# A change to a kernel

A Trainium2 kernel in raw Bass for eight cores. Each change is traced through the code before it is run; then its result is given, and at the end why.

## The reference

~~~python
import jax, jax.numpy as jnp
from jax import lax
import numpy as np
D_MODEL = 1024
BATCH = 8
SEQ = 2048
DEPTH = 1
DEC_BATCH = 128
DEC_SEQ = 8
PAST_LEN = 16384
PAGE_SIZE = 128
MIX_DIM = D_MODEL
CONV_DIM = MIX_DIM // 2
CONV_HEADS = 8
CONV_W = 3
POOL_DIM = MIX_DIM - CONV_DIM
POOL_WINDOWS = (2, 4, 8, 16)
POOL_GROUPS = len(POOL_WINDOWS)
POOL_GDIM = POOL_DIM // POOL_GROUPS
POOL_HIST = max(POOL_WINDOWS) - 1
IN_DIM = 3 * CONV_DIM + POOL_DIM
D_FF = 2816
EPS = 1e-6
kernel_name = "hybrid_conv_pool_macaron_decode_step"
def rmsnorm(x, g):
    xf = x.astype(jnp.float32)
    inv = lax.rsqrt(jnp.mean(xf * xf, axis=-1, keepdims=True) + EPS)
    return (xf * inv).astype(x.dtype) * g
def swiglu(h, w_gate, w_up, w_down):
    return (jax.nn.silu(h @ w_gate) * (h @ w_up)) @ w_down
def short_conv(u, hist, conv_w):
    T = u.shape[1]
    ext = jnp.concatenate([hist, u], axis=1)
    out = ext[:, 0:T] * conv_w[0]
    for k in range(1, CONV_W):
        out = out + ext[:, k:k + T] * conv_w[k]
    return out, ext[:, -(CONV_W - 1):]
def multi_scale_pool(p, hist, p0, pool_w, pool_scale):
    Bn, T, _ = p.shape
    ext = jnp.concatenate([hist, p], axis=1)
    extf = ext.astype(jnp.float32)
    cs = jnp.concatenate([jnp.zeros((Bn, 1, POOL_DIM), jnp.float32), jnp.cumsum(extf, axis=1)], axis=1)
    pos = p0 + jnp.arange(T, dtype=jnp.int32)
    outs = []
    for g, w in enumerate(POOL_WINDOWS):
        sl = slice(g * POOL_GDIM, (g + 1) * POOL_GDIM)
        wsum = cs[:, POOL_HIST + 1:POOL_HIST + 1 + T, sl] - cs[:, POOL_HIST + 1 - w:POOL_HIST + 1 - w + T, sl]
        cnt = jnp.minimum(pos + 1, w).astype(jnp.float32)[None, :, None]
        d = (wsum / cnt - extf[:, POOL_HIST:, sl]).astype(p.dtype)
        outs.append(jnp.einsum('btc,cd->btd', d, pool_w[g]))
    y = jnp.concatenate(outs, axis=-1) * pool_scale
    return y, ext[:, -POOL_HIST:]
def layer_step(x, conv_hist, pool_hist, p0,
               norm_ffn1, ffn1_gate, ffn1_up, ffn1_down,
               norm_mix, w_in, conv_w, pool_w, pool_scale, w_out,
               norm_ffn2, ffn2_gate, ffn2_up, ffn2_down, norm_final):
    x = x + 0.5 * swiglu(rmsnorm(x, norm_ffn1), ffn1_gate, ffn1_up, ffn1_down)
    h = rmsnorm(x, norm_mix)
    proj = h @ w_in
    gb = proj[..., 0:CONV_DIM]
    gc = proj[..., CONV_DIM:2 * CONV_DIM]
    u = proj[..., 2 * CONV_DIM:3 * CONV_DIM]
    p = proj[..., 3 * CONV_DIM:]
    conv_out, new_conv = short_conv(gc * u, conv_hist, conv_w)
    y_conv = gb * conv_out
    y_pool, new_pool = multi_scale_pool(p, pool_hist, p0, pool_w, pool_scale)
    x = x + jnp.concatenate([y_conv, y_pool], axis=-1) @ w_out
    x = x + 0.5 * swiglu(rmsnorm(x, norm_ffn2), ffn2_gate, ffn2_up, ffn2_down)
    return rmsnorm(x, norm_final), new_conv, new_pool
def setup_inputs(seed: int = 0) -> dict:
    key = jax.random.key(seed)
    ks = jax.random.split(key, 24)
    f = jnp.float32
    nrm = lambda k, shape, s: jax.random.normal(k, shape, f) * s
    return {
        "x_prompt": nrm(ks[0], (BATCH, SEQ, D_MODEL), 1.0),
        "x_sample": nrm(ks[1], (DEC_BATCH, DEC_SEQ, D_MODEL), 1.0),
        "state_conv": nrm(ks[2], (DEC_BATCH, CONV_W - 1, CONV_DIM), 0.5),
        "state_pool": nrm(ks[3], (DEC_BATCH, POOL_HIST, POOL_DIM), 1.0),
        "norm_ffn1": 1.0 + nrm(ks[4], (D_MODEL,), 0.05),
        "ffn1_gate": nrm(ks[5], (D_MODEL, D_FF), D_MODEL ** -0.5),
        "ffn1_up": nrm(ks[6], (D_MODEL, D_FF), D_MODEL ** -0.5),
        "ffn1_down": nrm(ks[7], (D_FF, D_MODEL), D_FF ** -0.5),
        "norm_mix": 1.0 + nrm(ks[8], (D_MODEL,), 0.05),
        "w_in": nrm(ks[9], (D_MODEL, IN_DIM), D_MODEL ** -0.5),
        "conv_w": nrm(ks[10], (CONV_W, CONV_DIM), CONV_W ** -0.5),
        "pool_w": nrm(ks[11], (POOL_GROUPS, POOL_GDIM, POOL_GDIM), POOL_GDIM ** -0.5),
        "pool_scale": 1.0 + nrm(ks[12], (POOL_DIM,), 0.05),
        "w_out": nrm(ks[13], (MIX_DIM, D_MODEL), MIX_DIM ** -0.5),
        "norm_ffn2": 1.0 + nrm(ks[14], (D_MODEL,), 0.05),
        "ffn2_gate": nrm(ks[15], (D_MODEL, D_FF), D_MODEL ** -0.5),
        "ffn2_up": nrm(ks[16], (D_MODEL, D_FF), D_MODEL ** -0.5),
        "ffn2_down": nrm(ks[17], (D_FF, D_MODEL), D_FF ** -0.5),
        "norm_final": 1.0 + nrm(ks[18], (D_MODEL,), 0.05),
    }
def reference(x_prompt, x_sample, state_conv, state_pool,
              norm_ffn1, ffn1_gate, ffn1_up, ffn1_down,
              norm_mix, w_in, conv_w, pool_w, pool_scale, w_out,
              norm_ffn2, ffn2_gate, ffn2_up, ffn2_down, norm_final):
    weights = (norm_ffn1, ffn1_gate, ffn1_up, ffn1_down,
               norm_mix, w_in, conv_w, pool_w, pool_scale, w_out,
               norm_ffn2, ffn2_gate, ffn2_up, ffn2_down, norm_final)
    hp, cp, pp = x_prompt, jnp.zeros((x_prompt.shape[0], CONV_W - 1, CONV_DIM), x_prompt.dtype), \
        jnp.zeros((x_prompt.shape[0], POOL_HIST, POOL_DIM), x_prompt.dtype)
    hs, cs_, ps = x_sample, state_conv.astype(x_sample.dtype), state_pool.astype(x_sample.dtype)
    for _ in range(DEPTH):
        hp, cp, pp = layer_step(hp, cp, pp, 0, *weights)
        hs, cs_, ps = layer_step(hs, cs_, ps, PAST_LEN, *weights)
    return (hp, hs, cp, pp, cs_, ps)
~~~

## The kernel

This version passes the check below. Parts that the changes do not touch are left out, as marked.

~~~python
import numpy as np
from collections import namedtuple
from contextlib import ExitStack
import concourse.bass as bass
import concourse.mybir as mybir
from concourse.bass_utils import run_bass_kernel_spmd
F32 = mybir.dt.float32
BF16 = mybir.dt.bfloat16
ALU = mybir.AluOpType
AF = mybir.ActivationFunctionType
NCORES = 8
D = 1024
DFF = 2816
KC = 8
TP = 2048
TS = 128
NTOK = TP + TS
NT = 17
SSEQ = 16
ST = 8
CONVD = 512
POOLD = 512
EPS = 1e-6
WINDOWS = (2, 4, 8, 16)
NPAIR = 11
STANDARD = frozenset(range(44))
BLOCKS = [[0], [1, 2], [3, 4], [5, 6], [7, 8], [9, 10]]
NHP = 2
MIX_ORDER = [0, 1, 2, 3, 4, 5, 6, 8, 7]
GU = namedtuple("GU", "n P jj tok0 N")
PR = namedtuple("PR", "n P mat m")
VV = namedtuple("VV", "P mat")
VC = namedtuple("VC", "P mat x")
MU = namedtuple("MU", "P x")
WC = namedtuple("WC", "P mat k")
TC = namedtuple("TC", "h k")
SG = namedtuple("SG", "n P")
DN = namedtuple("DN", "m blk tt dh")
DL = namedtuple("DL", "m blk i c0 N")
SQ = namedtuple("SQ", "n tt")
HP = namedtuple("HP", "n tt gi")
TR = namedtuple("TR", "n tt p")
FN = namedtuple("FN", "n tt")
FS = namedtuple("FS", "n tt")
WARM = namedtuple("WARM", "k")
PM = namedtuple("PM", "n g pr")
CV = namedtuple("CV", "n g i")
CA = namedtuple("CA", "n g i")
TB = namedtuple("TB", "n g i")
HL = namedtuple("HL", "n g i")
PX = namedtuple("PX", "n g pr")
HI = namedtuple("HI", "n g gi")
MP = namedtuple("MP", "n g pr")
CB = namedtuple("CB", "n g i")
PW = namedtuple("PW", "n g pr")
DT = namedtuple("DT", "n g gi")
WO = namedtuple("WO", "n g ti dh")
LW = namedtuple("LW", "P pch")
LM = namedtuple("LM", "what")
LD = namedtuple("LD", "what")
GB = namedtuple("GB", "k i")
def mix_tiles(g):
    return [16] if g == 8 else [2 * g, 2 * g + 1]
def spread(core, fill, lo, hi):
    out = []
    done = 0
    for i, c in enumerate(core):
        out.append(c)
        want = 0 if i < lo else len(fill) if i >= hi - 1 else (i - lo + 1) * len(fill) // (hi - lo)
        while done < want:
            out.append(fill[done])
            done += 1
    return out + fill[done:]
def pass_tiles(h):
    return list(range(8)) if h % 2 == 0 else list(range(8, 17))
class Plan:
    def __init__(self):
# ... lines 78 to 94 left out
        for h in (0, 1):
            self.half(h)
        self.n_prod1 = self.count.get(PR, 0)
        self.last_down(1)
        self.add((LD, "zero"))
# ... lines 100 to 102 left out
    def num(self, kind):
        self.count[kind] = self.count.get(kind, 0) + 1
        return self.count[kind] - 1
    def add(self, *us):
        for u in us:
            self.put(u)
    def put(self, u):
        kind = u[0]
        if kind in (VV, VC, MU, WC, TC, WARM, LW, LM, LD, GB):
            self.units.append(kind(*u[1:]))
            return
        if kind is PR:
            P, mat, m = u[1:]
            if m == 3:
                self.seq_of[P, mat] = len(self.seq_of)
            self.units.append(PR(self.num(PR), P, mat, m))
            self.prod_of[P, mat, m] = self.count[PR]
        elif kind is GU:
            self.units.append(GU(self.num(GU), *u[1:]))
# ... lines 122 to 129 left out
            for P in u[1]:
                self.down_of[P] = self.count[DN]
        elif kind in (SQ, FS):
            self.norm_of[u[1]] = self.num(SQ)
            self.units.append(kind(self.norm_of[u[1]], u[1]))
        elif kind in (HP, FN):
            self.units.append(kind(self.norm_of[u[1]], *u[1:]))
        elif kind is TR:
            p = None
            if u[2]:
                p, self.tr = self.tr, self.tr + 1
            self.units.append(TR(self.norm_of[u[1]], u[1], p))
        else:
            self.units.append(kind(self.num(kind), *u[1:]))
    def start(self):
        def gu(q, jj):
            return (GU, 0, jj, 256 * q, 256)
        def norm(tt):
            return (SQ, tt), (HP, tt, 0)
        self.add((GB, 0, 0), (WARM, 8), *norm(0), *norm(1))
        self.add((TR, 0, True), (TR, 1, True), (WARM, 2), *norm(2))
        self.add(gu(0, 0), (SQ, 3), (HP, 3, 0), (TR, 2, True))
        self.add(gu(0, 1), (TR, 3, True), *norm(4), (LW, 1, "g"))
        self.add(gu(1, 0), *norm(5), (TR, 4, True), (LW, 1, "u"))
        self.add(gu(1, 1), (TR, 5, True), *norm(6), (LW, 0, "d"))
        self.add(gu(2, 0), (TR, 6, True), *norm(7))
        self.add(gu(2, 1), (TR, 7, True), (LW, 2, "g"))
        self.add(gu(3, 0), gu(3, 1))
    def downs(self, h, pairs):
        blk = tuple(11 * h + p for p in pairs)
        return [(DN, blk, tt, dh) for tt in pass_tiles(h) for dh in range(2)]
    def strassen(self, P):
        core = [(PR, P, 0, 3), (PR, P, 0, 4), *self.tail, (PR, P, 0, 1), (PR, P, 0, 5), (VV, P, 0), (PR, P, 0, 2),
                (PR, P, 1, 3), (PR, P, 1, 4), (PR, P, 0, 6), (PR, P, 0, 7), (VC, P, 0, 22), (VC, P, 0, 11),
                (PR, P, 1, 1), (PR, P, 1, 5), (VV, P, 1), (MU, P, 12), (PR, P, 1, 2), (MU, P, 21)]
        self.tail = [(PR, P, 1, 6), (PR, P, 1, 7), (VC, P, 1, 22), (VC, P, 1, 11)]
        return core
    def standard(self, P, tok):
        core = [(GU, P, jj, tok + 512 * k, 512) for k in range(2) for jj in range(2)]
        core[1:1] = self.tail
        self.tail = []
        return core
    def half(self, h):
        B = NPAIR * h
        tok = 128 * pass_tiles(h)[0]
        for p in range(NPAIR):
            P = B + p
            if P in STANDARD:
                core = self.standard(P, tok) if P else []
            else:
                core = self.strassen(P)
            if h % 2:
                core.append((SG, P))
            downs = self.pending
            if p % 2 and p > 1:
                downs, self.pending = downs[:12], downs[12:]
            else:
                self.pending = []
            if P == 43:
                self.finish(downs + core)
                return
            if p == 0:
                n = len([u for u in core if u[0] is not SG])
                core = spread(core[:n], downs[:11], 0, n) + core[n:] + downs[11:]
            elif p > 1 and p % 2 == 0:
                if P in STANDARD:
                    core = downs + core
                else:
                    core = spread(core, downs, 0, core.index((PR, P, 1, 5)))
            else:
                lo = 4 if p > 1 else 0
                core = spread(core, downs, lo, len(core) - 1)
            sums = []
            if p == 0 and any(B + q not in STANDARD for q in range(NPAIR)):
                i = max([k for k, u in enumerate(core) if u[0] is GU] + [-1]) + 1
                j = max(i - 4, 0)
                core[j:i] = [(TC, h, k) for k in range(3)] + core[j:i] + [(TC, h, k) for k in range(3, 5 + h % 2)]
            if P + 1 not in STANDARD and p < 10:
                sums += [(WC, P + 1, mat, k) for k in (5, 2, 1, 7, 6) for mat in range(2)]
            if p == 0:
                core = spread(core, sums, len(core) // 2, len(core) + 1)
            else:
                core = spread(core, sums, 4, len(core) - 2)
            core = spread(core, self.steps(h, p), 4, len(core) - 4)
            if P + 2 <= 43 and P not in (20, 21):
                late = [(LW, P + 2, "g"), (LW, P + 2, "u")]
                if P == 0:
                    late = [late[1], (LW, 1, "d"), (LW, 2, "d")]
                if P in STANDARD:
                    core += late
                else:
                    core.insert(next(k for k, u in enumerate(core) if u[:4] == (PR, P, 0, 5)), late[0])
                    core.insert(next(k for k, u in enumerate(core) if u[:4] == (PR, P, 1, 1)) + 1, late[1])
            if P == 20:
                core.append((LM, "early"))
            elif P == 21:
                i = 2 if P in STANDARD else next(k for k, u in enumerate(core) if u[:4] == (PR, P, 0, 5))
                core[i:i] = [(LM, "i0"), (LM, "i1")]
                core += self.tail
                self.tail = []
                core += [(LM, "i3p")]
            self.add(*core)
            blk = [b for b in BLOCKS if b[-1] == p]
            if blk:
                self.pending = self.downs(h, blk[0]) + [(LW, B + q + 3, "d") for q in blk[0]
                                                        if B + q + 3 <= 43 and B + q + 3 not in (22, 23, 24)]
    def steps(self, h, p):
        out = []
        if h == 0 and 1 <= p <= 9:
            out = [(SQ, p + 7), (HP, p + 7, 0), (TR, p + 7, False)]
        elif h == 1 and 1 <= p <= 8:
            out = [(SQ, p - 1), (HP, p - 1, 1), (TR, p - 1, False)]
            if p == 1:
                out = [(GB, 1, 1), (LD, "gbc2")] + out
        elif h == 2 and p == 0:
            out = [(SQ, 15), (HP, 14, 0), (TR, 14, False), (HP, 15, 0), (TR, 15, False)]
        elif h == 3 and 1 <= p <= 8:
            out = [(FS, p - 1), (FN, p - 1)]
            if p == 1:
                out = [(GB, 3, 1)] + out
        return out
    def finish(self, core):
        gu = [u for u in core if u[0] is GU]
        i = core.index(gu[2])
        rest = [u for u in core[i:] if u[0] is GU]
        sg = [u for u in core if u[0] is SG]
        self.add(*core[:i], *sg)
        downs = [u for u in self.downs(3, BLOCKS[-1])]
        first = downs[0:8]
        self.add(rest[0], *first[0:4], rest[1])
        order = first[4:] + downs[8:16]
        later = []
        k = 0
# ... lines 263 to 274 left out
        for i, (c0, n) in enumerate(((0, 512), (512, 256), (768, 256))):
            self.add((DL, downs[0][1], i, c0, n))
    def last_down(self, h):
        core = self.pending
        self.pending = []
        self.add(*core)
    def conv(self, g, i):
        self.cv_of[g, i] = self.count.get(CV, 0)
        self.add((CV, g, i))
    def behind(self, g, i, *kinds):
        for kind in kinds:
            self.units.append(kind(self.cv_of[g, i], g, i))
    def halo(self, g, i):
        if g != 8:
            self.units.append(HL(4 * g + i, g, i))
    def pool_in(self, g, pr):
        self.pw_of[g, pr] = self.count.get(PW, 0)
        self.add((PW, g, pr))
    def pool_copy(self, g, pr):
        self.units.append(PX(self.pw_of[g, pr], g, pr))
    def mean(self, g, gi):
        n = self.num(DT)
        self.units.extend([DT(n, g, gi), HI(n, g, gi)])
    def maps(self, g):
        n = self.count.get(PM, 0)
        self.add((PM, g, 0), (PM, g, 1))
        self.units.extend([MP(n, g, 0), MP(n + 1, g, 1)])
        self.pm_of[g] = n + 2
    def out(self, g, ti, dh):
        self.add((WO, g, ti, dh))
        self.wo_of[g] = self.count[WO]
    def mixer(self):
        for k, g in enumerate(MIX_ORDER):
# ... lines 308 to 318 left out
            if k == 0:
                self.add((LM, "o"), (LD, "mixer_in"))
            if k and not final:
                self.pool_in(g, 0)
            self.behind(g, 0, CA, TB)
            if late:
                self.add((SQ, late[0]))
            if k and not final:
                self.pool_copy(g, 0)
            self.halo(g, 1)
            self.behind(g, 0, CB)
            if k and not final:
                self.pool_in(g, 1)
            self.conv(g, 1)
# ... lines 333 to 377 left out
            self.maps(g)
            if not final and MIX_ORDER[k + 1] != 8:
                self.halo(MIX_ORDER[k + 1], 0)
            if g == 8:
# ... lines 382 to 390 left out
def build_nc():
    nc = bass.Bass("TRN2", target_bir_lowering=False)
    def din(name, shape):
        return nc.dram_tensor(name, list(shape), F32, kind="ExternalInput").ap()
    def dout(name, shape):
        return nc.dram_tensor(name, list(shape), F32, kind="ExternalOutput").ap()
# ... lines 397 to 420 left out
    xres = nc.alloc_sbuf_tensor("xres", [128, NT, D], F32)
    hT = nc.alloc_sbuf_tensor("hT", [128, KC, NTOK], BF16)
    W = nc.alloc_sbuf_tensor("wts", [128, 24 * 1024], BF16)
    TX = nc.alloc_sbuf_tensor("tx", [128, 3072], F32)
    TXS = nc.alloc_sbuf_tensor("txs", [128, 512], F32)
    AT = nc.alloc_sbuf_tensor("at", [128, 3072], F32)
    aTs = nc.alloc_sbuf_tensor("ats", [128, 3, 2, 128], BF16)
    SCR = nc.alloc_sbuf_tensor("scr", [128, 4096], F32)
    hp = nc.alloc_sbuf_tensor("hp", [128, NHP, D], BF16)
    junk = nc.alloc_sbuf_tensor("junk", [128, D], BF16)
    gbc = nc.alloc_sbuf_tensor("gbc", [128, 2, D], F32)
    stt = nc.alloc_sbuf_tensor("stt", [128, 32], F32)
    nhalf = nc.alloc_sbuf_tensor("nhalf", [128, 1], F32)
    deps = nc.alloc_sbuf_tensor("deps_t", [128, 1], F32)
    cw = nc.alloc_sbuf_tensor("cw", [128, 16], F32)
    rc = nc.alloc_sbuf_tensor("rc", [128, 16], F32)
# ... lines 437 to 440 left out
    def sbuf(k):
        return SCR[:, 512 * k:512 * k + 512]
    def scratch(P, mat):
        k = 2 * (plan.seq_of[P, 0] // 2 % 2) if mat == 0 else 6
        return sbuf(k), sbuf(k + 1)
# ... lines 446 to 462 left out
    ps = [nc.alloc_psum_tensor("ps%d" % b, [128, 512], F32) for b in range(8)]
# ... lines 464 to 466 left out
    CELL = {("p", i): 10 + i for i in range(4)}
# ... lines 468 to 470 left out
    def cell(nm, i):
        return W[:, CELL[nm, i] * 1024:(CELL[nm, i] + 1) * 1024]
    def slot_no(P, mat):
        return (2 * P + mat) % 5 if P < 22 else (2 * (P - 23) + mat) % 5
    def w_base(P, mat):
        return (10 + 2 * mat) * 1024 if P == 22 else 3584 * slot_no(P, mat)
    def raw(P, mat):
        return W[:, w_base(P, mat):w_base(P, mat) + 2048].rearrange("p (j k f) -> p j k f", j=2, k=8)
    def blkw(P, mat, k):
        return W[:, w_base(P, mat) + 512 * k:w_base(P, mat) + 512 * (k + 1)]
    def wd(P):
        return W[:, 18432 + 2048 * (P % 3):18432 + 2048 * (P % 3 + 1)].rearrange("p (j d) -> p j d", j=2)
    W_OF = {1: 4, 2: 5, 3: 0, 4: 3, 5: 6, 6: 2, 7: 1}
    W_SUM = {1: (0, 3, ALU.add, 4), 2: (2, 3, ALU.add, 5), 5: (0, 1, ALU.add, 6), 6: (0, 2, ALU.subtract, 2),
             7: (3, 1, ALU.subtract, 1)}
    W_ORDER = (5, 2, 1, 7, 6)
    def tok_blk(h, k, half):
        t0 = 128 * pass_tiles(h)[0] + 512 * half
        return hT[:, 4 * k:4 * k + 4, t0:t0 + 512]
    def rhs_of(h, m):
        if m in (1, 6, 7):
            return tx[:, (1, 6, 7).index(m), :, :]
        return {2: tok_blk(h, 0, 0), 3: tok_blk(h, 0, 1), 4: tok_blk(h, 1, 0), 5: tok_blk(h, 1, 1)}[m]
    def stat(n, j):
        return stt[:, (n % 4) * 4 + j:(n % 4) * 4 + j + 1]
    def geom(g):
        if g == 8:
            return True, TP, TS, SSEQ, ST, 15
        return False, g * 256, 256, 1, 256, 16
    def v3(ap, s):
        return ap.rearrange("p (s t) -> p s t", s=s)
    def psh(h):
        return ps[h][:, 0:256]
    def p_ext(g, gi):
        if g == 8:
            return pexts[:, gi, :].rearrange("p (s e) -> p s e", s=SSEQ)
        return pext[:, gi, :].rearrange("p (s e) -> p s e", s=1)
    def v_ext(g, n, i):
        if g == 8:
            return vexts[:, i, :].rearrange("p (s e) -> p s e", s=SSEQ)
        return vext[:, n % 2, :].rearrange("p (s e) -> p s e", s=1)
    PB = (4, 7)
# ... lines 513 to 519 left out
    LASTMIX = plan.count[CV]
# ... lines 521 to 529 left out
    TC_NO = {}
# ... lines 531 to 533 left out
    WC_NO = {}
# ... lines 535 to 558 left out
    with ExitStack() as es:
        def sem(name):
            return es.enter_context(nc.semaphore(name))
# ... lines 562 to 570 left out
        v_tc, v_wc = sem("v_tc"), sem("v_wc")
# ... lines 572 to 575 left out
        p_w, p_wc = sem("p_w"), sem("p_wc")
# ... lines 577 to 613 left out
        def hp_slot(n):
            return hp[:, hp_no[n] % NHP, :]
        def wait_hp_free(e, n):
            k = hp_no[n] - NHP
            if k >= 0 and order_hp[k] in tr_unit:
                o = order_hp[k]
                if tr_unit[o].p is None:
                    e.wait_ge(q_tr[tr_wait[o][0]], tr_wait[o][1])
                else:
                    e.wait_ge(s_tr, tr_unit[o].p + 1)
        def wait_hT(e, n):
            if tr_unit[n].p is None:
                e.wait_ge(q_tr[tr_wait[n][0]], tr_wait[n][1])
            elif tr_unit[n].p % 2 == 0:
                e.wait_ge(a_tr, tr_unit[n].p // 2 + 1)
            else:
                e.wait_ge(v_tr, tr_unit[n].p // 2 + 1)
        def wait_used(e, P, mat):
            if mat == 2:
                e.wait_ge(s_down, plan.down_of[P])
            elif P in STANDARD:
                e.wait_ge((s_gate, s_up)[mat], plan.mul_of[P])
            else:
                e.wait_ge(s_prod, products[P, mat, 7])
            if mat < 2 and P in plan.sg_of:
                e.wait_ge(s_sample, plan.sg_of[P] + 1)
        def wait_raw(e, P, mat):
            if P == 0 and mat < 2:
                e.wait_ge(q_piece["gu"[mat], 0], 16)
                e.wait_ge(q_piece["gu"[mat], 1], 16)
            elif P == 22 and mat < 2:
                e.wait_ge(q_p22[mat], 16)
            elif mat == 2:
                e.wait_ge(q_wd[P % 3], 16 * loads_of[P, 2])
            else:
                e.wait_ge(q_ring[slot_no(P, mat)], 16 * loads_of[P, mat])
        @block.sync
        def _(e):
            def load_x(tt):
                e.dma_start(out=xres[:, tt, :], in_=xp[tt * 128:(tt + 1) * 128, :] if tt < 16 else xs[:, :]).then_inc(
                    q_x[tt], 16)
            def load_gbc(k, i, g_ap):
                e.dma_start(out=gbc[:, i, :], in_=g_ap.partition_broadcast(128)).then_inc(q_gbc[k], 16)
# ... lines 657 to 704 left out
        def _(e):
            def load(src, dst, done):
                e.dma_start(out=dst, in_=src.rearrange("j p f -> p j f")).then_inc(done, 16)
            def cells(c0, n):
                return W[:, c0 * 1024:(c0 + n) * 1024].rearrange("p (j f) -> p j f", j=n)
            def piece(pch, j):
                mat = "gu".index(pch)
                load(ffn_w[0][mat][j:j + 1], W[:, w_base(0, mat) + 1024 * j:w_base(0, mat) + 1024 * (j + 1)].rearrange(
                    "p (j f) -> p j f", j=1), q_piece[pch, j])
            def pair_load(P, mat):
                p = P % NPAIR
                src = ffn_w[P // 22][mat][2 * p:2 * p + 2]
                if mat == 2:
                    load(src, wd(P), q_wd[P % 3])
                else:
                    load(src, W[:, w_base(P, mat):w_base(P, mat) + 2048].rearrange("p (j f) -> p j f", j=2),
                         q_p22[mat] if P == 22 else q_ring[slot_no(P, mat)])
            def root(n):
                e.wait_ge(a_sq, n + 1)
                e.tensor_tensor(out=stat(n, 1), in0=stat(n, 0), in1=deps[:, :], op=ALU.add).then_inc(p_add, 1)
                e.wait_ge(p_add, n + 1)
                e.tensor_tensor(out=stat(n, 2), in0=stat(n, 1), in1=nhalf[:, :], op=ALU.pow).then_inc(p_root, 1)
            e.iota(iot[:, :], [[1, 128]], base=0, channel_multiplier=-1,
                   allow_small_or_imprecise_dtypes=True).then_inc(p_iota, 1)
            e.memset(nhalf[:, :], -0.5).then_inc(p_init, 1)
            e.memset(deps[:, :], float(D) * EPS).then_inc(p_init, 1)
            e.iota(rc[:, :], [[1, 16]], base=1, channel_multiplier=0,
                   allow_small_or_imprecise_dtypes=True).then_inc(p_init, 1)
            e.wait_ge(p_init, 3)
            root(0)
# ... lines 735 to 743 left out
            for u in units:
# ... lines 745 to 791 left out
                elif type(u) is WC and u.mat == 0:
                    a, b, op, o = W_SUM[u.k]
                    wait_raw(e, u.P, 0)
                    if u.k in (6, 7):
                        e.wait_ge(p_wc, WC_NO[u.P, 0, 2 if u.k == 6 else 5])
                    e.tensor_tensor(out=blkw(u.P, 0, o), in0=blkw(u.P, 0, a), in1=blkw(u.P, 0, b),
                                    op=op).then_inc(p_wc, 1)
                elif type(u) is PW:
                    sample, tok0, N, S, T, H = geom(u.g)
                    L = H + T
                    for gi in (2 * u.pr, 2 * u.pr + 1):
# ... lines 803 to 807 left out
                        if sums:
                            e.wait_ge(p_sum, sums)
                        lo, sh, k = 0, 1, 0
                        while 2 * sh < w:
                            e.tensor_tensor(out=bufs[k % 2][:, :, lo + sh:L], in0=cur[:, :, lo + sh:L],
                                            in1=cur[:, :, lo:L - sh], op=ALU.add).then_inc(p_sum, 1)
                            sums += 1
                            e.wait_ge(p_sum, sums)
                            cur = bufs[k % 2]
                            lo, sh, k = lo + sh, 2 * sh, k + 1
# ... lines 818 to 836 left out
        def _(e):
# ... lines 838 to 841 left out
            for u in units:
# ... lines 843 to 870 left out
                elif type(u) is PR and u.m in (3, 4):
                    q = plan.seq_of[u.P, u.mat]
                    S = q // 2
# ... lines 874 to 883 left out
                elif type(u) is PR and u.mat == 0 and u.m in (5, 2):
                    S = plan.seq_of[u.P, 0] // 2
# ... lines 886 to 889 left out
                    if standard_before:
                        e.wait_ge(v_mul, standard_before)
                    e.activation(out=sbuf(4 + x), in_=ps[x][:, :], func=AF.Silu).then_inc(a_s12, 1)
                    if x:
                        strassen_before = 2 * S + 2
# ... lines 895 to 899 left out
                elif type(u) is SG:
# ... lines 901 to 903 left out
                    if u.P >= 33:
                        e.wait_ge(s_out, plan.count[WO])
                    e.activation(out=sgs[:, :], in_=ps[4][:, 0:256], func=AF.Silu).then_inc(a_sam, 1)
                elif type(u) is HL:
                    n = plan.cv_of[u.g, u.i]
# ... lines 909 to 916 left out
                elif type(u) is CV:
                    N = geom(u.g)[2]
# ... lines 919 to 922 left out
                elif type(u) is TB:
# ... lines 924 to 934 left out
                    e.activation(out=v3(tb, S), in_=ve[:, :, 2:2 + T], func=AF.Copy,
                                 scale=cw[:, u.i * 3 + 2:u.i * 3 + 3]).then_inc(a_tb, 1)
                    if not sample:
                        e.activation(out=vhalo[:, u.i, :], in_=ve[:, 0, T:T + 2], func=AF.Copy).then_inc(a_keep, 1)
                elif type(u) is PX:
                    sample, tok0, N, S, T, H = geom(u.g)
                    e.wait_ge(s_pin, u.n + 1)
                    for gi in (2 * u.pr, 2 * u.pr + 1):
# ... lines 943 to 948 left out
                        c0 = (gi % 2) * 256
                        e.activation(out=p_ext(u.g, gi)[:, :, H:H + T], in_=v3(ps[PB[u.pr]][:, c0:c0 + N], S),
                                     func=AF.Copy).then_inc(a_pext, 1)
                elif type(u) is HI and u.g != 8:
# ... lines 953 to 955 left out
                elif type(u) is MP:
                    N = geom(u.g)[2]
# ... lines 958 to 961 left out
                    for gi in (2 * u.pr, 2 * u.pr + 1):
                        c0 = (gi % 2) * 256
                        e.activation(out=mixT[:, mb, 4 + gi, 0:N], in_=ps[PB[u.pr]][:, c0:c0 + N], func=AF.Copy,
                                     scale=cw[:, 12 + gi:13 + gi]).then_inc(a_map, 1)
                elif type(u) is DL:
# ... lines 967 to 979 left out
        def _(e):
# ... lines 981 to 988 left out
            def wait_aT(P):
                if P - 3 in plan.down_of:
                    e.wait_ge(s_down, plan.down_of[P - 3])
                if P in (22, 23, 24):
                    e.wait_ge(q_st[0], 16)
                    e.wait_ge(q_st[1], 16)
            for u in units:
# ... lines 996 to 999 left out
                elif type(u) is HP:
# ... lines 1001 to 1003 left out
                    e.scalar_tensor_tensor(out=hp_slot(u.n), in0=xres[:, u.tt, :], scalar=stat(u.n, 2),
                                           in1=gbc[:, u.gi, :], op0=ALU.mult, op1=ALU.mult).then_inc(v_norm, 1)
                elif type(u) is TR and u.p is not None and u.p % 2 == 1:
                    e.wait_ge(s_tr, u.p + 1)
                    e.tensor_copy(out=hT[:, :, u.tt * 128:(u.tt + 1) * 128],
                                  in_=ps[tr_bank[1]][:, :].bitcast(BF16).rearrange("p (a b) -> p a b", a=KC)
                                  ).then_inc(v_tr, 1)
                elif type(u) is GU:
                    t0 = u.tok0 % 1024
                    e.wait_ge(a_silu, u.n + 1)
                    e.wait_ge(s_up, u.n + 1)
                    wait_aT(u.P)
                    e.tensor_tensor(out=aT[:, u.P % 3, u.jj, t0:t0 + u.N], in0=sbuf(4 + u.n % 2)[:, 0:u.N],
                                    in1=ps[2 * (u.n % 2) + 1][:, 0:u.N], op=ALU.mult).then_inc(v_mul, 1)
                elif type(u) is TC:
                    tiles = [t for t in pass_tiles(u.h) if u.k == 5 or t < 16]
# ... lines 1020 to 1033 left out
                    if u.k == 5:
                        b1, b2 = hT[:, 0:4, TP:NTOK], hT[:, 4:8, TP:NTOK]
                        e.tensor_tensor(out=txs[:, 0, :, :], in0=b1, in1=b2, op=ALU.subtract)
                        e.tensor_tensor(out=txs[:, 1, :, :], in0=b2, in1=b1, op=ALU.subtract).then_inc(v_tc, 1)
                    else:
# ... lines 1039 to 1041 left out
                        e.tensor_tensor(out=out, in0=in0, in1=in1, op=op).then_inc(v_tc, 1)
                elif type(u) is WC and u.mat == 1:
                    a, b, op, o = W_SUM[u.k]
                    wait_raw(e, u.P, 1)
                    if u.k in (6, 7):
                        e.wait_ge(v_wc, WC_NO[u.P, 1, 2 if u.k == 6 else 5])
                    e.tensor_tensor(out=blkw(u.P, 1, o), in0=blkw(u.P, 1, a), in1=blkw(u.P, 1, b),
                                    op=op).then_inc(v_wc, 1)
                elif type(u) is VV:
                    q = plan.seq_of[u.P, u.mat]
                    s3 = scratch(u.P, u.mat)[0]
                    e.wait_ge(p_w, q + 1)
                    e.wait_ge(s_prod, products[u.P, u.mat, 1])
                    e.tensor_tensor(out=s3, in0=s3, in1=ps[4][:, :], op=ALU.add).then_inc(v_v, 1)
                elif type(u) is VC:
                    q = plan.seq_of[u.P, u.mat]
# ... lines 1058 to 1063 left out
                    buf = s4 if u.x == 22 else s3
                    e.tensor_tensor(out=buf, in0=s3, in1=ps[2 * u.mat + (u.x == 22)][:, :],
                                    op=ALU.subtract).then_inc(v_c, 1)
                    if u.mat == 1:
                        S = q // 2
# ... lines 1069 to 1073 left out
                elif type(u) is MU:
                    S = plan.seq_of[u.P, 1] // 2
# ... lines 1076 to 1079 left out
                    wait_aT(u.P)
                    e.tensor_tensor(out=aT[:, u.P % 3, j, t0:t0 + 512], in0=sbuf(4 + x), in1=ps[2 + x][:, :],
                                    op=ALU.mult).then_inc(v_mp, 1)
                elif type(u) is SG:
# ... lines 1084 to 1086 left out
                    e.tensor_tensor(out=aTs[:, u.P % 3, :, :], in0=sgs[:, :].rearrange("p (j t) -> p j t", j=2),
                                    in1=ps[4][:, 256:512].rearrange("p (j t) -> p j t", j=2),
                                    op=ALU.mult).then_inc(v_sam, 1)
                elif type(u) is DN:
                    xs_ = xres[:, u.tt, u.dh * 512:(u.dh + 1) * 512]
                    e.wait_ge(s_down, u.m + 1)
                    e.scalar_tensor_tensor(out=xs_, in0=ps[bank_of[u]][:, 0:512], scalar=0.5, in1=xs_, op0=ALU.mult,
                                           op1=ALU.add).then_inc(v_res, 1)
                elif type(u) is FN:
# ... lines 1096 to 1103 left out
                elif type(u) is CA:
                    sample, tok0, N, S, T, H = geom(u.g)
                    ve = v_ext(u.g, u.n, u.i)
                    if sample:
# ... lines 1108 to 1114 left out
                elif type(u) is CB:
                    sample, tok0, N, S, T, H = geom(u.g)
                    ve = v_ext(u.g, u.n, u.i)
                    Bb = Bsbs[u.n % 2][:, 0:N]
# ... lines 1119 to 1131 left out
                elif type(u) is DT:
                    sample, tok0, N, S, T, H = geom(u.g)
                    w = WINDOWS[u.gi]
                    pe_ = p_ext(u.g, u.gi)
# ... lines 1136 to 1139 left out
                    first = u.g == 0
                    ins = e.scalar_tensor_tensor(out=v3(dT[:, u.gi, 0:N], S), in0=fin, scalar=1.0 / w,
                                                 in1=pe_[:, :, H:H + T], op0=ALU.mult, op1=ALU.subtract)
                    if first:
                        ins.then_inc(v_init, 1)
                        e.wait_ge(v_init, 2 * u.gi + 3)
                        e.tensor_tensor(out=fin[:, 0, 0:w - 1], in0=fin[:, 0, 0:w - 1], in1=rc[:, 0:w - 1],
                                        op=ALU.mult).then_inc(v_init, 1)
                        e.wait_ge(v_init, 2 * u.gi + 4)
                        ins = e.tensor_tensor(out=dT[:, u.gi, 0:w - 1], in0=fin[:, 0, 0:w - 1],
                                              in1=pe_[:, 0, H:H + w - 1], op=ALU.subtract)
                    ins.then_inc(v_mean, 1)
                elif type(u) is WO:
                    xs_ = xres[:, mix_tiles(u.g)[u.ti], u.dh * 512:(u.dh + 1) * 512]
                    e.wait_ge(s_out, u.n + 1)
                    e.tensor_tensor(out=xs_, in0=ps[bank_of[u]][:, 0:512], in1=xs_, op=ALU.add).then_inc(v_res, 1)
                elif type(u) is DL:
                    xs_ = xres[:, 16, u.c0:u.c0 + u.N]
                    e.wait_ge(s_down, u.m + 1)
                    e.scalar_tensor_tensor(out=xs_, in0=ps[bank_of[u]][:, 0:u.N], scalar=0.5, in1=xs_, op0=ALU.mult,
                                           op1=ALU.add).then_inc(v_last, 1)
                    e.wait_ge(v_last, 1 + 2 * u.i)
# ... lines 1162 to 1169 left out
        def _(e):
            def warm(k):
                for _ in range(8 * k):
                    e.matmul(ps[5][:, 0:128], lhsT=idb[:, :], rhs=idb[:, :], start=True, stop=True)
            def wait_down_weights(blk):
                for P in blk:
                    wait_raw(e, P, 2)
            strassen = 0
            standard = 0
            samples = 0
            last_q = {}
            e.wait_ge(s_id, 2)
            for u in units:
                if type(u) is WARM:
                    warm(u.k)
                elif type(u) is TR and u.p is not None:
                    e.wait_ge(v_norm, hp_no[u.n] + 1)
                    if u.p >= 2:
                        if u.p % 2 == 0:
                            e.wait_ge(a_tr, u.p // 2)
                        else:
                            e.wait_ge(v_tr, u.p // 2)
                    pst = ps[tr_bank[u.p % 2]][:, :].bitcast(BF16)
                    for kc in range(KC):
                        ins = e.transpose(out=pst[:, kc * 128:(kc + 1) * 128],
                                          in_=hp_slot(u.n)[:, kc * 128:(kc + 1) * 128], identity=idb[:, :])
                    ins.then_inc(s_tr, 1)
                elif type(u) is GU:
                    norms = norm1_no if u.P < 22 else norm2_no
                    if u.jj == 0:
                        for tt in range(u.tok0 // 128, (u.tok0 + u.N) // 128):
                            wait_hT(e, norms[tt])
                    for mat, done, freed in ((0, s_gate, a_silu), (1, s_up, v_mul)):
                        bank = 2 * (u.n % 2) + mat
                        if u.P == 0:
                            e.wait_ge(q_piece["gu"[mat], u.jj], 16)
                        elif u.jj == 0:
                            wait_raw(e, u.P, mat)
                        if u.n >= 2:
                            e.wait_ge(freed, u.n - 1)
                        if u.n % 2 in last_q:
                            e.wait_ge(v_c, 2 * last_q[u.n % 2] + 2)
                        if GU1 <= u.n < GU1 + 2:
                            e.wait_ge(a_c, LASTMIX)
                            e.wait_ge(a_b, LASTMIX)
                            e.wait_ge(v_cu, LASTMIX)
                        for kc in range(KC):
                            ins = e.matmul(ps[bank][:, 0:u.N], lhsT=raw(u.P, mat)[:, u.jj, kc, :],
                                           rhs=hT[:, kc, u.tok0:u.tok0 + u.N], start=(kc == 0), stop=(kc == KC - 1))
                        ins.then_inc(done, 1)
                    standard += 1
                elif type(u) is PR:
                    q = plan.seq_of[u.P, u.mat]
                    h = u.P // NPAIR
                    bank = {3: 2 * u.mat, 5: 2 * u.mat, 7: 2 * u.mat, 4: 2 * u.mat + 1, 2: 2 * u.mat + 1,
                            6: 2 * u.mat + 1, 1: 4}[u.m]
                    if u.m in (3, 4):
                        wait_raw(e, u.P, u.mat)
                    else:
                        e.wait_ge((p_wc, v_wc)[u.mat], WC_NO[u.P, u.mat, u.m])
                    if u.m in (1, 6, 7, 3, 4):
                        e.wait_ge(v_tc, TC_NO[h, {1: 0, 6: 1, 7: 2, 3: 3, 4: 4}[u.m]])
                    if u.m in (3, 4):
                        if u.mat in last_q:
                            e.wait_ge(v_c, 2 * last_q[u.mat] + 2)
                        e.wait_ge(a_silu, standard)
                        e.wait_ge(v_mul, standard)
                    elif u.m == 1:
                        if q:
                            e.wait_ge(v_v, q)
                        else:
                            e.wait_ge(a_tr, 4)
                        if samples:
                            e.wait_ge(v_sam, samples)
                        if u.P >= 22:
                            e.wait_ge(a_map, 4 * len(MIX_ORDER))
                        strassen += 1
                        last_q[u.mat] = q
                    elif u.m in (5, 2):
                        e.wait_ge(a_copy, 2 * q + (1 if u.m == 5 else 2))
                    elif u.mat == 0:
                        e.wait_ge(a_s12, q + (1 if u.m == 7 else 2))
                    else:
                        e.wait_ge(v_mp, q - 1 + (1 if u.m == 7 else 2))
                    for k in range(4):
                        ins = e.matmul(ps[bank][:, :],
                                       lhsT=blkw(u.P, u.mat, W_OF[u.m])[:, 128 * k:128 * (k + 1)],
                                       rhs=rhs_of(h, u.m)[:, k, :], start=(u.m in (3, 4, 1) and k == 0),
                                       stop=(u.m in (7, 6, 1) and k == 3))
                    ins.then_inc(s_prod, 1)
                elif type(u) is SG:
                    norms = norm1_no if u.P < 22 else norm2_no
                    wait_hT(e, norms[16])
                    if strassen:
                        e.wait_ge(v_v, strassen)
                    if samples:
                        e.wait_ge(v_sam, samples)
                    if u.P >= 22:
                        e.wait_ge(a_map, 4 * len(MIX_ORDER))
                    B1, B2 = hT[:, 0:4, TP:NTOK], hT[:, 4:8, TP:NTOK]
                    if u.P not in STANDARD:
                        e.wait_ge(v_tc, TC_NO[u.P // NPAIR, 5])
                    for mat in range(2):
                        if u.P in STANDARD:
                            wait_raw(e, u.P, mat)
                        else:
                            e.wait_ge((p_wc, v_wc)[mat], WC_NO[u.P, mat, 2])
                            e.wait_ge((p_wc, v_wc)[mat], WC_NO[u.P, mat, 5])
                        for j in range(2):
                            c0 = 256 * mat + 128 * j
                            for kc in range(KC):
                                if u.P in STANDARD:
                                    w, t = raw(u.P, mat)[:, j, kc, :], hT[:, kc, TP:NTOK]
                                elif kc < 4:
                                    w, t = blkw(u.P, mat, (0, 3)[j]), txs[:, j, kc, :]
                                    w = w[:, 128 * kc:128 * (kc + 1)]
                                else:
                                    w, t = blkw(u.P, mat, (6, 5)[j]), (B2, B1)[j][:, kc - 4, :]
                                    w = w[:, 128 * (kc - 4):128 * (kc - 3)]
                                ins = e.matmul(ps[4][:, c0:c0 + 128], lhsT=w, rhs=t, start=(kc == 0),
                                               stop=(kc == KC - 1))
                    ins.then_inc(s_sample, 1)
                    samples += 1
                elif type(u) in (DN, DL):
                    tt = 16 if type(u) is DL else u.tt
                    c0, n = (u.c0, u.N) if type(u) is DL else (512 * u.dh, 512)
                    if tt == 16:
                        e.wait_ge(v_sam, plan.sg_of[u.blk[-1]] + 1)
                    else:
                        for P in u.blk:
                            if P in STANDARD:
                                e.wait_ge(v_mul, plan.mul_at[P, tt])
                            else:
                                e.wait_ge(v_mc, plan.seq_of[P, 1] + 1)
# ... lines 1304 to 1309 left out
                    for k, (P, j) in enumerate(mm):
                        if tt == 16:
                            a = aTs[:, P % 3, j, :]
                        else:
                            a = aT[:, P % 3, j, tt % 8 * 128:(tt % 8 + 1) * 128]
                        ins = e.matmul(ps[bank_of[u]][:, 0:n], lhsT=a, rhs=wd(P)[:, j, c0:c0 + n], start=(k == 0),
                                       stop=(k == len(mm) - 1))
                    ins.then_inc(s_down, 1)
                elif type(u) is CV:
                    sample, tok0, N, S, T, H = geom(u.g)
                    for tt in mix_tiles(u.g):
                        if u.i == 0:
                            wait_hT(e, normm_no[tt])
                    for j, nm in enumerate(("C", "u", "B")):
# ... lines 1324 to 1332 left out
                        else:
                            was = c - 4
                            e.wait_ge((a_c, v_cu, a_b)[was % 3], was // 3 + 1)
                        for kc in range(KC):
                            ins = e.matmul(psh(h)[:, 0:N], lhsT=cell(nm, u.i)[:, 128 * kc:128 * (kc + 1)],
                                           rhs=hT[:, kc, tok0:tok0 + N], start=(kc == 0), stop=(kc == KC - 1))
                        ins.then_inc(s_cub, 1)
                elif type(u) is PW:
                    sample, tok0, N, S, T, H = geom(u.g)
                    if u.n < 2:
                        e.wait_ge(q_mixp, 16)
# ... lines 1344 to 1351 left out
                    for gi in (2 * u.pr, 2 * u.pr + 1):
                        c0 = (gi % 2) * 256
                        for kc in range(KC):
                            ins = e.matmul(ps[PB[u.pr]][:, c0:c0 + N], lhsT=cell("p", gi)[:, 128 * kc:128 * (kc + 1)],
                                           rhs=hT[:, kc, tok0:tok0 + N], start=(kc == 0), stop=(kc == KC - 1))
                    ins.then_inc(s_pin, 1)
                elif type(u) is PM:
                    sample, tok0, N, S, T, H = geom(u.g)
                    if u.n == 0:
                        e.wait_ge(q_pool, 16)
                    e.wait_ge(v_mean, dt_no[u.g, 2 * u.pr + 1] + 1)
                    e.wait_ge(a_pext, 4 * mixbase[u.g] + 2 * u.pr + 2)
                    for gi in (2 * u.pr, 2 * u.pr + 1):
                        c0 = (gi % 2) * 256
                        ins = e.matmul(ps[PB[u.pr]][:, c0:c0 + N], lhsT=poolw[:, gi, :], rhs=dT[:, gi, 0:N], start=True,
                                       stop=True)
                    ins.then_inc(s_map, 1)
                elif type(u) is WO:
                    mb = mixbase[u.g] % 2
# ... lines 1371 to 1377 left out
                    for c in range(8):
                        ins = e.matmul(ps[bank_of[u]][:, 0:512], lhsT=mixT[:, mb, c, u.ti * 128:(u.ti + 1) * 128],
                                       rhs=cell("o", c)[:, u.dh * 512:(u.dh + 1) * 512],
                                       start=(c == 0), stop=(c == 7))
                    ins.then_inc(s_out, 1)
    return nc
_NC_CACHE = {}
def kernel(x_prompt, x_sample, state_conv, state_pool,
# ... lines 1386 to 1390 left out
    def by_column(w):
        w = f32(w)
        return np.ascontiguousarray(w.reshape(KC, 128, w.shape[1] // 128, 128).transpose(2, 1, 0, 3)).reshape(-1, 128, D)
    def by_row(w):
        return f32(w).reshape(-1, 128, D)
# ... lines 1396 to 1403 left out
    def by_channel(s, width):
        s = s.reshape(SSEQ, -1, 4, 128).transpose(3, 2, 0, 1)
        s = np.pad(s, ((0, 0), (0, 0), (0, 0), (0, width - s.shape[3])))
        return np.ascontiguousarray(s).reshape(128, 4 * SSEQ * width)
    in_maps = []
    for c in range(NCORES):
# ... lines 1410 to 1414 left out
        in_maps.append(m)
    if "nc" not in _NC_CACHE:
        _NC_CACHE["nc"] = build_nc()
    nc = _NC_CACHE["nc"]
# ... lines 1419 to 1432 left out
~~~

## The check

Each version is built for the chip and then run in the instruction-level simulator with its race detector on. The run must end, and the outputs must be finite and agree with the reference within bounds. A version can fail by a data race, a semaphore race, a deadlock, NaN or inf, wrong values, a read of memory that it has not written, or a refusal by the build. The simulator fills memory that was never written with NaN and refuses most reads of bytes that still belong to an earlier tile. The race detector takes semaphore waits and drains, with what follows from them, as order. Queue order serves between TensorE's matmuls and transposes, except in the row-tile case below; on another engine it does not order a compute instruction's write after an earlier compute instruction's read, whatever the distance. It also counts as data races, when nothing orders them, two engines on one PSUM bank and 32-partition quadrant, reads included; two matmuls from different row tiles of one tiling mode into one bank and quadrant; and two Pool instructions in which different Q7 cores both read or both write the same 16 partitions, the cores being counted from each operand's start partition. A wait on an engine's compute instruction covers its earlier compute instructions. Most reads of SBUF or PSUM bytes last written under another tensor's name are refused, padding included.

## Change 1, to the kernel above

~~~diff
--- before.py
+++ after.py
@@ -23,7 +23,7 @@
 EPS = 1e-6
 WINDOWS = (2, 4, 8, 16)
 NPAIR = 11
-STANDARD = frozenset(range(44))
+STANDARD = frozenset((0, 11, 22, 33, 43))
 BLOCKS = [[0], [1, 2], [3, 4], [5, 6], [7, 8], [9, 10]]
 NHP = 2
 MIX_ORDER = [0, 1, 2, 3, 4, 5, 6, 8, 7]
@@ -190,7 +190,7 @@
                 return
             if p == 0:
                 n = len([u for u in core if u[0] is not SG])
-                core = spread(core[:n], downs[:11], 0, n) + core[n:] + downs[11:]
+                core = spread(core[:n], downs[:11], n - 4, n) + core[n:] + downs[11:]
             elif p > 1 and p % 2 == 0:
                 if P in STANDARD:
                     core = downs + core
@@ -1255,7 +1255,7 @@
                         ins = e.matmul(ps[bank][:, :],
                                        lhsT=blkw(u.P, u.mat, W_OF[u.m])[:, 128 * k:128 * (k + 1)],
                                        rhs=rhs_of(h, u.m)[:, k, :], start=(u.m in (3, 4, 1) and k == 0),
-                                       stop=(u.m in (7, 6, 1) and k == 3))
+                                       stop=(k == 3), skip_group_check=True)
                     ins.then_inc(s_prod, 1)
                 elif type(u) is SG:
                     norms = norm1_no if u.P < 22 else norm2_no
~~~

### Trace

1. Hunk by hunk.
 - `STANDARD` shrinks from all 44 pairs to {0, 11, 22, 33, 43}. The other 39 pairs turn into PR/VV/VC/MU units. This brings in TC and WC sums, `tx`, `txs`, SCR slots, banks 0-4, and `v_tc`, `p_wc`/`v_wc`, `v_c`, `v_mp`, `v_mc`.
 - In `half`, at p == 0, the first 11 DNs move from `lo = 0` to `lo = n - 4`.
 - The PR matmul takes `stop=(k == 3)` and `skip_group_check=True`; `start` is unchanged.

2. Hunk 2, P=11. `standard` gives 4 GUs with the tail of P=10 put in by `core[1:1] = self.tail`. The order is GU, PR6, PR7, VC22, VC11, GU, GU, GU, so n=8 and lo=4. Do DNs of block [9,10] come before P=10's products? `spread` first emits after i=4, which is VC11, with want = 1*11//4 = 2. The DN wait `v_mc >= seq_of[P,1]+1` thus follows PR6 and PR7 on TensorE. For P=0, core and downs are both empty. No cycle here.

3. A middle trip, P=3: the core has 22 units and P=2's tail sits at indices 2-5. With lo=4 and 12 downs, i=4 gives 12//17 = 0 and i=5 gives 24//17 = 1. The first DN again follows VC11. P=4 spreads the rest before `(PR, P, 1, 5)`, hence before the MUs, whose `wait_aT` needs `down_of[1]`. Closed.

4. PSUM for products. Bank 2*mat takes m=3, 5, 7; bank 2*mat+1 takes 4, 2, 6; bank 4 takes m=1. Only 3, 4 and 1 start, at k=0. Does a start clear another open group? Each bank holds one chain, and m=3/4 wait `v_c >= 2*last_q+2`, so the former chain has been read. The Trainium skill's PSUM page says that `last_mm` has no effect on hardware and that a synchronised read in mid-group is allowed. m=5 waits `a_copy`, and m=7 and 6 wait `a_s12` or `v_mp`. The stop flag changes no number.

5. Standard after Strassen, P=11: first GU is n=8 (eight GUs in `start`), banks 0 and 1. It waits `a_silu >= 7`, `v_mul >= 7` and `v_c >= 2*last_q[0]+2`. The next GU, n=9, uses banks 2 and 3 and waits on `last_q[1]`, whose PR6/PR7 lie ahead of it. Fine.

6. What do the products read? `rhs_of` gives `tx` for m in (1, 6, 7), but for m=3 it gives `tok_blk(h, 0, 1)` and for m=4 `tok_blk(h, 1, 0)`, which are hT itself. The lhsT of m=3 is block 0 and that of m=4 block 3. With `W_SUM` this is Strassen, where m=3 needs B12-B22 and m=4 needs B21-B11. PR m=3/4 waits `v_tc` for TC 3/4. The TC destinations are left out, yet the products are only right if TC 3 and 4 put those differences into hT in place.

7. Who still reads these hT blocks as plain activations? For p == 0, `core[:j]... + [(TC, h, k) for k in range(3, 5 + h % 2)]` places TC 3 and 4 after the last GU, so pairs 0, 11, 22 and 33 precede the overwrite. SG reads tokens TP and up, untouched by TC 3/4; TC 5 writes `txs`.

8. Pair 43 is the last of half 3 and is standard. TC 3/4 for h=3 are queued at P=33, ten pairs earlier. Its GUs use tok = 1024 and 1536 with `rhs=hT[:, kc, u.tok0:u.tok0 + u.N]` and `raw(43, mat)`. For tok 1024, kc 4-7 hold B21-B11; for tok 1536, kc 0-3 hold B12-B22. The result is W1·B11 + W2·(B21-B11) rather than W1·B11 + W2·B21.

9. Is anything put back? TC k runs 0-5 only, once per half; `half` goes straight to `finish(downs + core)` at P == 43, and the shown parts of `finish` add GU, SG, DN and DL. Twelve lines of `finish` are left out, but they come after both `rest` GUs have been added. `WC` sums are skipped since 43 is in `STANDARD`. Weights are plain, since the all-standard version passes. Had TC 3/4 not written hT, m=3 and m=4 would be wrong instead.

10. Order: pair 43's GUs follow PRs that waited on `v_tc`, so this is an ordered read of changed values, finite and written. All prompt tokens of the second half get one of eleven pair contributions of FFN2 wrong, well above bf16 rounding.

11. Forecast: the group flags and the moved DNs close. Slot reuse in SCR and the left-out waits of TC, VC and TR cannot be settled from the printed lines. The certain fault is pair 43 reading hT after its blocks became differences, so wrong values are expected.

Verdict before the run: it gives wrong values (chance of passing: 7 in 100).

### Result

The version gave wrong values.

~~~text
output 0 (8, 2048, 1024): relative error 5.199e-02 (under 2e-2 is asked for); farthest at (6, 1803, 819): 0.6188961267471313 for 0.12620681524276733
output 1 (128, 8, 1024): relative error 3.668e-03 (under 2e-2 is asked for); farthest at (68, 6, 855): -0.7350181341171265 for -0.7130287885665894
output 2 (8, 2, 512): relative error 4.559e-03 (under 2e-2 is asked for); farthest at (0, 0, 261): -2.1743531227111816 for -2.1461341381073
output 3 (8, 15, 512): relative error 3.136e-03 (under 2e-2 is asked for); farthest at (6, 5, 199): -0.4886760115623474 for -0.5018953084945679
output 4 (128, 2, 512): relative error 3.994e-03 (under 2e-2 is asked for); farthest at (63, 1, 119): 4.2855377197265625 for 4.251171112060547
output 5 (128, 15, 512): relative error 2.054e-03 (under 2e-2 is asked for); farthest at (9, 8, 25): -0.903742790222168 for -0.8909978866577148
~~~

## Trying a fix

Steps 8 and 9 found it: output 0's 5.199e-02, farthest at token 1803, is pair 43's GUs reading hT differences as activations. Weight sums on the undifferenced blocks can restore the products. Keeping hT as it is avoids another rounding; only pair 43 meets this.

~~~diff
--- before.py
+++ after.py
@@ -207,4 +207,6 @@
             if P + 1 not in STANDARD and p < 10:
                 sums += [(WC, P + 1, mat, k) for k in (5, 2, 1, 7, 6) for mat in range(2)]
+            elif p < 10 and any(B + q not in STANDARD for q in range(NPAIR)):
+                sums += [(WC, P + 1, mat, k) for k in (5, 2) for mat in range(2)]
             if p == 0:
                 core = spread(core, sums, len(core) // 2, len(core) + 1)
@@ -1214,6 +1216,13 @@
                             e.wait_ge(a_b, LASTMIX)
                             e.wait_ge(v_cu, LASTMIX)
+                        changed = u.P % NPAIR > 0 and (u.P // NPAIR, 4) in TC_NO
+                        if changed:
+                            e.wait_ge(v_tc, TC_NO[u.P // NPAIR, 4])
+                            e.wait_ge((p_wc, v_wc)[mat], WC_NO[u.P, mat, (5, 2)[u.jj]])
                         for kc in range(KC):
-                            ins = e.matmul(ps[bank][:, 0:u.N], lhsT=raw(u.P, mat)[:, u.jj, kc, :],
+                            w = raw(u.P, mat)[:, u.jj, kc, :]
+                            if changed and (kc < 4) == (u.tok0 % 1024 == 0):
+                                w = blkw(u.P, mat, (6, 5)[u.jj])[:, 128 * (kc % 4):128 * (kc % 4 + 1)]
+                            ins = e.matmul(ps[bank][:, 0:u.N], lhsT=w,
                                            rhs=hT[:, kc, u.tok0:u.tok0 + u.N], start=(kc == 0), stop=(kc == KC - 1))
                         ins.then_inc(done, 1)
~~~

For tokens from 1024, (W1+W2)·B11 + W2·(B21-B11) gives the plain product; from 1536, W1·(B12-B22) + (W1+W2)·B22 does. WC 5 and 2 write blocks 6 and 5, outside the raw weights, after the load that waits for the slot's former readers. Group flags stay. The risk is left-out numbering of WC units, likely a plain count, and a smaller error elsewhere in output 0 that the large one hid. Chance of passing: 86 in 100.

The patched version passed the check.

The run confirms the cure: output 0 now agrees, and the WC numbering, a guess at left-out lines, held; no chip ran the patched version. "avoids another rounding" holds for hT alone: the weight sums are written as bf16 in `W`, so they round instead. All three hunks of the change stay, none tested alone. The added `v_tc` wait is surplus order, since pair 42's products already waited for it. The price is four WC sums; no other place needs mending.

## Why change 1 failed

The rule comes from the code: `rhs_of` gives m=3 and m=4 blocks of hT itself, so once TC 3 and 4 have run, a plain `raw` product over those blocks needs a summed weight on the partner block, unless the plain blocks are restored or kept elsewhere. The TC destination lines are left out; the repair's algebra fits only differences in place. Before the change `any(...)` at p == 0 was false, so no TC was issued and hT stayed plain. A chip would compute the same wrong sums; this follows from the code and is not run there.

The trace in hindsight. The forecast was right. Step 8 decided it, resting on step 6's inference from `rhs_of` about TC lines that are left out; steps 7 and 9 showed that only pair 43 follows the overwrite. Step 9's list for `finish`, "add GU, SG, DN and DL", is incomplete: `core[:i]` also holds pair 42's tail of PR and VC units. Recounted: 39 Strassen pairs, n=8 and lo=4 at P=11, 22 units at P=3, twelve lines left out in `finish`. The left-out waits that step 11 kept open raised no complaint, and the patched version passes the simulator, which settles nothing about a chip.

To carry over. When some pairs move to a scheme that overwrites a shared operand in place, list every remaining plain reader by its position after the overwrite, the last pair of each half included, and for each either read before the overwrite, keep or restore the plain operand, or redo the product with the changed operand.
